# A change to a kernel

A Trainium2 kernel in raw Bass. Each change is traced through the code before it is run; then its result is given, and at the end why.

## The inputs

From the reference program:

~~~python
D_MODEL = 1024
BATCH = 1
SEQ = 1024
DEPTH = 2
N_EVEN = (DEPTH + 1) // 2
N_ODD = DEPTH // 2
LRU_WIDTH = 512
LRU_BLOCKS = 8
LRU_BLOCK = LRU_WIDTH // LRU_BLOCKS
LRU_CONV = 4
LRU_C = 8.0
MLA_HEADS = 8
Q_LORA = 256
KV_LORA = 128
QK_NOPE = 64
QK_ROPE = 32
V_HEAD = 64
ROPE_THETA = 10000.0
Q_BLOCK = 128
EVEN_IN = 2 * LRU_WIDTH + Q_LORA + KV_LORA + QK_ROPE
EVEN_MIX = LRU_WIDTH + MLA_HEADS * V_HEAD
M_HEADS = 4
M_QK = 128
M_V = 256
M_CHUNK = 64
GATE_CAP = 15.0
ODD_IN = 2 * M_HEADS * M_QK + 2 * M_HEADS * M_V + 2 * M_HEADS
ODD_MIX = M_HEADS * M_V
D_FF = 2816
FFN_CONV = 3
EPS = 1e-6
kernel_name = "hybrid_rglru_mla_mlstm_convffn"
~~~

The reference program's inputs, by name, type and shape:

~~~text
x: float32 [1, 1024, 1024]
positions: int32 [1, 1024]
e_norm_g: float32 [1, 1024]
e_w_in: float32 [1, 1024, 1440]
e_lru_conv_w: float32 [1, 4, 512]
e_lru_conv_b: float32 [1, 512]
e_lru_w_a: float32 [1, 8, 64, 64]
e_lru_b_a: float32 [1, 8, 64]
e_lru_w_x: float32 [1, 8, 64, 64]
e_lru_b_x: float32 [1, 8, 64]
e_lru_lambda: float32 [1, 512]
e_q_norm_g: float32 [1, 256]
e_w_qb: float32 [1, 256, 768]
e_kv_norm_g: float32 [1, 128]
e_w_kvb: float32 [1, 128, 1024]
e_w_out: float32 [1, 1024, 1024]
o_norm_g: float32 [1, 1024]
o_w_in: float32 [1, 1024, 3080]
o_b_igate: float32 [1, 4]
o_b_fgate: float32 [1, 4]
o_out_norm_g: float32 [1, 1024]
o_w_out: float32 [1, 1024, 1024]
f_norm_g: float32 [2, 1024]
f_w_up: float32 [2, 1024, 5632]
f_conv_w: float32 [2, 3, 5632]
f_conv_b: float32 [2, 5632]
f_w_down: float32 [2, 2816, 1024]
final_norm_g: float32 [1024]
~~~

## The kernel

This version passes the check below. Parts that the changes do not touch are left out, as marked.

~~~python
from contextlib import ExitStack
import numpy as np
import concourse.bass as bass
from concourse import mybir
ALU = mybir.AluOpType
ACT = mybir.ActivationFunctionType
F32 = mybir.dt.float32
F32R = mybir.dt.float32r
I32 = mybir.dt.int32
AX_X = mybir.AxisListType.X
P = 128
D = 1024
S = 1024
HALF = 512
KT = D // P
TT = S // P
# ... lines 17 to 21 left out
HEADS = 8
NOPE, ROPE, VH = 64, 32, 64
# ... lines 24 to 45 left out
STEPS = 7 * FG
# ... lines 47 to 49 left out
XRING = 8
# ... lines 51 to 76 left out
        self.eng, self.sem, self.n, self.shift = eng, sem, 0, 0
# ... lines 78 to 93 left out
def build(nc, wt, xt, pos, par, con, wqb, wkvb, wlru, wg, spill, out):
    with ExitStack() as ctx:
# ... lines 96 to 98 left out
        def sem(name):
            if name not in sems:
                sems[name] = ctx.enter_context(nc.semaphore(name))
            return sems[name]
# ... lines 103 to 120 left out
        small = at("small", c0, [P, 96])
# ... lines 122 to 144 left out
        vtok = at("vtok", sh, [P, TT, HEADS * VH])
# ... lines 146 to 155 left out
        lat = at("lat", x0, [P, 3, S])
# ... lines 157 to 205 left out
            return 20 + k
        vaug = at("vaug", sh, [P, TT, MH, MVA])
        q1 = sh + 33 * KB
        qT = at("qT", q1, [P, MH, S])
        kT = at("kT", q1 + 16 * KB, [P, MH, S])
        m1 = q1 + 32 * KB
        cst = at("cst", m1, [P, MH, MVA])
        mw = at("mw", m1 + 4 * KB + 256, [P, 2, MH * P])
        ginfo = at("ginfo", m1 + 8 * KB + 256, [P, 640])
        gaT = at("gaT", m1 + 10 * KB + 768, [P, P])
        gAT = at("gAT", m1 + 11 * KB + 256, [P, P])
        gMT = at("gMT", m1 + 11 * KB + 768, [P, P])
        gparts = at("gparts", m1 + 10 * KB + 768, [P, P], F32R)
        wgs = at("wgs", q1 + 20 * KB, [P, KT * P])
        wghi = at("wghi", q1 + 24 * KB, [P, KT * P], F32R)
        grow = xnf[0:16, 1, :]
        junk = at("junk", m1 + 12 * KB + 768, [P, MV])
        gz, gt, gsp, ga, gnb = (ginfo[:, a:b] for a, b in ((0, 64), (64, 128), (128, 160), (160, 192), (192, 224)))
        gex = ginfo[:, 224:256]
        m_row, m_next, ml_row = ginfo[0:1, 256:288], ginfo[0:1, 260:292], ginfo[0:1, 292:324]
        g_exp = ginfo[:, 384:512]
        g_row = ginfo[0:1, 512:576]
        g_last = ginfo[0:32, 576:577]
        g_mcol = ginfo[0:32, 577:578]
        gsel = ginfo[:, 580:620]
        msw = at("msw", nw, [P, 2, MH * P])
        mkw = at("mkw", nw + 4 * KB, [P, 2, MH * P])
        mnum = at("mnum", nw + 8 * KB, [P, MH, MVA])
        mtx = at("mtx", nw + 12 * KB + 256, [P, MH * P], F32R)
        mtmp = at("mtmp", nw + 14 * KB + 256, [P, MVA])
        mhn = at("mhn", nw + 15 * KB + 512, [P, MH, MV])
        identr = at("identr", nw + 19 * KB + 512, [P, P], F32R)
        onesr = at("onesr", 104 * KB + C_TRI * 4, [P, P], F32R)
        masksr = at("masksr", 104 * KB + C_MASKQ * 4, [P, P], F32R)
        assert nw + 19 * KB + 512 + P * 4 <= sh
        ident = cons[:, C_ID:C_ID + P]
        ones = cons[:, C_ONE:C_ONE + P]
        tri = cons[:, C_TRI:C_TRI + P]
        maskq = cons[:, C_MASKQ:C_MASKQ + P]
        masks = cons[:, C_MASKS:C_MASKS + P]
        std, rstd = small[:, 0:8], small[:, 8:16]
        eps = small[:, 16:17]
        lcoef, lexp = small[:, 20:24], small[:, 80:84]
        l0, l1, l2, l3 = small[:, 24:28], small[:, 28:32], small[:, 32:36], small[:, 36:40]
        nmax, rsum, rinv = small[:, 40:42], small[:, 84:88], small[:, 44:46]
        mss, mden, mrd, mt2, msd, mrs, msc = (small[:, 48 + 4 * n:52 + 4 * n] for n in range(7))
        one_col = ones[:, 0:1]
        order = [6, 7, 0, 1, 4, 5, 2, 3]
        turns = [(4, 6, 2), (5, 0, 2), (7, 2, 4)]
# ... lines 255 to 260 stand in the diff
            return pars[:, _cols[name] + i:_cols[name] + i + n]
        ps = psum("ps", [P, 8, HALF])
        first_tile_banks = (0, 2, 6)
        halves = [slice(s * HALF, (s + 1) * HALF) for s in range(2)]
        w_landed = [sem(f"w_landed{n}") for n in range(STAGE)]
        w_hi, w_ready, w_used = sem("w_hi"), sem("w_ready"), sem("w_used")
        x_in = [sem(f"landed{k}") for k in range(KT)]
        x_second = [sem(f"x_piece{k}") for k in range(KT)]
        half_done = sem("half_done")
        def block_hi(q):
            return whi[:, 2 + q % 4 // 2, q % 2 * HALF:(q % 2 + 1) * HALF]
        def block_lo(q):
            return wlo[:, 2 + q % 4 // 2, q % 2 * HALF:(q % 2 + 1) * HALF]
        hops = nc.dram_tensor("hops", (FG * P, 7 * HALF), F32, kind="Internal").ap()
        LAYER = {"F0": 0, "F1": 1}
        per_layer = {"b_hi": BLOCKS, "b_ready": BLOCKS, "b_used": BLOCKS, "b_sum": 4 * SF, "ev": 2 * SF, "uv": 5 * SF,
                     "up_read": 4 * PF, "tap": 4 * FT, "conv": 4 * FT, "silu": 2 * FT, "prod": 2 * FT, "h_sum": 4 * FG,
                     "x_hi": STEPS, "x_lo": STEPS, "down": 21, "down_read": 28, "made": 4 * FG, "up_free": SF,
                     "up_landed0": 32 * ((SF + 1) // 2), "up_landed1": 32 * (SF // 2)}
        def counts(L, name):
            return lambda n: (sem(name), LAYER[L] * per_layer[name] + n)
        X11, X21, X22, X12, XT1, XT2, XT4 = range(7)
        XT3 = X12
        WHOLE = 3
        steps = [("A12", X21), ("A11", X11), ("S2", XT2), ("S3", XT3), ("A22", XT4), ("S1", XT1), ("S4", X22)]
        targets = [(0, 0), (0, 0), (0, 1), (4, 1), (4, 0), (4, 1), (0, 1)]
        chain_banks = [(1, 0, 2, 3)] + 4 * [(4, 5, 6, 7)] + 2 * [(1, 0, 2, 3)]
        fresh = (0, 1, 5)
        def up_tile(f):
            return 0 if f == 0 else 2 + 6 * ((f - 1) // 2) + 2 * ((f - 1) % 2)
        def down_tile(k):
            g, j = k // 2, k % 2
            return 2 + 6 * g + (4 if g < FG - 1 else 2) + j
        def up_stage(i):
            return (stage[:, 0, :], stage[:, 1, :]) if i % 2 == 0 else (stage2[0][:, :], stage2[1][:, :])
        def up_quarters(i):
            sg, sv = up_stage(i)
            return sg[:, 0:HALF], sg[:, HALF:1024], sv[:, 0:HALF], sv[:, HALF:1024]
        def x_piece(n):
            return (x_early if n < 2 * XRING else x_late)[n % XRING][:, :]
        def x_landed(L, n):
            before = LAYER[L] * len(range(n % XRING, STEPS, XRING))
            return sem(f"x_piece{n % XRING}"), 16 * (1 + before + n // XRING + 1)
        def raw_landed(L, g, n):
            return sem(f"raw_landed{g}"), 16 * (2 * LAYER[L] + n)
        def pairs_on(k):
            return len(range(k, FG, KT))
        def pair_landed(L, g):
            before = 32 if L == "F0" else 32 + 32 * pairs_on(g % KT) + 16
            return x_in[g % KT], before + 32 * (g // KT + 1)
# ... lines 311 to 458 left out
        def nbase(name, kind):
            before = norms[:norms.index(name)]
            wide = [n for n in before if n not in small_norms]
            return {"sq": sum(len(units(n)) for n in before), "acc": 2 * (KT - 2) * len(wide),
                    "half": 2 * len(before), "piece": 2 * KT * len(wide)}[kind]
# ... lines 464 to 627 left out
                             start=True, stop=True).then_inc(sem("norm_bc"), 1)
# ... lines 629 to 634 left out
        def act_std(act, name, s):
            act.wait_ge(sem("norm_mean"), nbase(name, "half") + s + 1)
            nc.scalar.activation(std[:, 4 * s:4 * s + 4], ps[:, norm_banks[name][s], 0:4], ACT.Sqrt,
                                 bias=eps).then_inc(sem("norm_std"), 1)
# ... lines 639 to 652 left out
        def act_round(act, name, n):
            act.wait_ge(sem("norm_xn"), nbase(name, "piece") + n + 1)
            nc.scalar.copy(ahi[:, n % KT, halves[n // KT]], norm_piece(name, n)).then_inc(sem("norm_hi"), 1)
# ... lines 656 to 660 left out
        def dve_accumulate(dve, name, k, s):
# ... lines 662 to 665 left out
            part = before = sums[:, halves[s]]
            if name in ("n1", "nf"):
                before = ps[:, 0 if (k, s) in ((2, 0), (3, 0)) else 5 + 2 * s, :]
                part = ps[:, 0 if (k, s) in ((1, 0), (2, 0)) else 5 + 2 * s, :]
                if (k, s) == (4, 0):
                    before = sums[:, halves[s]]
                if (k, s) in ((3, 0), (KT - 2, 0), (KT - 2, 1)):
                    part = sums[:, halves[s]]
            nc.vector.tensor_tensor(part, squares[:, 0, halves[s]] if k == 1 else before,
# ... lines 675 to 685 left out
                dve.wait_ge(sem("norm_bc"), nbase(name, "half") + n // KT + 1)
# ... lines 687 to 871 left out
        def act_mlp(act, L, t0, layer, next_norm):
# ... lines 873 to 895 left out
            def evac(n, gv):
# ... lines 897 to 899 left out
                for s in range(2):
# ... lines 901 to 904 left out
                    nc.scalar.copy(buf[:, 2 + s * HALF:2 + (s + 1) * HALF],
# ... lines 906 to 912 left out
            def round_piece(k, n, dst):
                nc.scalar.copy(dst, pieces[place(k, n)][:, :]).then_inc(sem("t_hi"), 1)
# ... lines 915 to 917 left out
            def up_block(q):
# ... lines 919 to 928 left out
                nc.scalar.copy(block_hi(q), src).then_inc(sem("b_hi"), 1)
            def down_block(n):
# ... lines 931 to 938 left out
                nc.scalar.copy(block_hi(UPS + n), step_weights(n)).then_inc(sem("b_hi"), 1)
# ... lines 940 to 944 left out
            def operand_hi(n):
                act.wait_ge(*b_used(UPS - 2 if n < 4 else UPS + n - 3))
                act.wait_ge(*x_landed(L, n))
                nc.scalar.copy(x_hi[n % 4][:, :], x_piece(n)).then_inc(sem("x_hi"), 1)
            def up_step(i):
# ... lines 950 to 955 left out
                nc.scalar.copy(upg[:, 2 + HALF:2 + S], ps[:, 0, :]).then_inc(sem("ev"), 1)
# ... lines 957 to 960 left out
                def first_half():
                    act.wait_ge(*b_used(q + (6 if i else 5)))
                    nc.scalar.copy(upg[:, 2:2 + HALF], ps[:, 0, :]).then_inc(sem("ev"), 1)
# ... lines 964 to 1041 left out
            nc.vector.wait_ge(sem("norm_bc"), nbase("nf", "half") + 2 * s + 1)
# ... lines 1043 to 1291 left out
        def _(pe):
# ... lines 1293 to 1311 left out
                    if n == KT + 5:
                        pe_spread(pe, "n0", 0, diag)
                    if n == 2 * KT:
                        pe_sums(pe, "n0", 1, sq)
                    if n == 2 * KT + 4:
                        pe_spread(pe, "n0", 1, diag)
            def lru_gates(j):
                pe.wait_ge(sem("xc_ready"), j + 1)
                pe.wait_ge(sem("wlfix_in"), j + 1)
                if j == 0:
                    pe.wait_ge(sem("rbc_in"), 2)
                    pe.wait_ge(sem("xr_out"), 4)
                else:
                    pe.wait_ge(sem("lru_r"), j)
                    pe.wait_ge(sem("lru_i"), j)
                for g in range(2):
                    for s in range(2):
                        nc.tensor.matmul(ps[:, 4 + 2 * g + s, :], wlfix[:, j % 2, g * P:(g + 1) * P],
                                         xc[:, s * HALF:(s + 1) * HALF], start=True, stop=True
                                         ).then_inc(sem("lru_pre"), 1)
            pe.wait_ge(sem("idle_in"), 1)
            for _ in range(WARM):
                nc.tensor.matmul(ps[:, 7, 0:P], xnf[:, 0, 0:P], xnf[:, 0, 0:P], start=True, stop=True)
            pe.wait_ge(sem("const_in"), 16)
            raw_tiles()
            m_tile(pe, 3, 3 % RING, (0, 1), lambda s: pe.wait_ge(sem("xr_out"), s + 1))
            lru_gates(0)
            for j in range(2, LRU_T):
                m_tile(pe, 2 * j, 2 * j % RING, (2, 3),
                       lambda s: pe.wait_ge(sem("gt_out"), 1) if j == 2 else pe.wait_ge(sem("xr_out"), 2 * j + s - 1))
                lru_gates(j - 1)
                m_tile(pe, 2 * j + 1, (2 * j + 1) % RING, (0, 1), lambda s: pe.wait_ge(sem("gt_out"), j))
            t = 2 * LRU_T
            m_tile(pe, t, t % RING, (2, 3), lambda s: pe.wait_ge(sem("xr_out"), 2 * LRU_T + s - 1))
            lru_gates(LRU_T - 1)
            m_tile(pe, t + 1, (t + 1) % RING, (0, 1), lambda s: pe.wait_ge(sem("gt_out"), LRU_T))
            for s in range(2):
                pe_sums(pe, "nk", s, sqb)
            pe.wait_ge(sem("lru_r"), LRU_T)
            m_tile(pe, t + 2, (t + 2) % RING, (4, 5))
            for s in range(2):
                pe_spread(pe, "nk", s, diagb)
            pe.wait_ge(sem("lru_i"), LRU_T)
            def latent_sums(s):
                if s == 1:
                    pe.wait_ge(sem("lat_in"), 3)
                    for half in range(2):
                        pe_sums(pe, "nq", half, sqb)
            m_tile(pe, t + 3, (t + 3) % RING, (6, 7), latent_sums)
            for s in range(2):
# ... lines 1362 to 1370 stand in the diff
                if part == 0:
                    pe.wait_ge(sem("wh_in"), h * 2)
                    pe.wait_ge(sem("wh_rest"), h)
                    pe.wait_ge(sem("dve_lat"), 4)
                if part in (0, 3):
                    pe.wait_ge(sem("k_nope"), h * 2 + part // 3)
                else:
                    pe.wait_ge(sem("q_turned"), h * 2 + part)
                s = part % 2
                tok = halves[s]
                if part < 2:
                    for k in range(2):
                        wc = slice(k * P, (k + 1) * P)
                        nc.tensor.matmul(ps[:, bank, :], wh_hi[:, par, wc], lat_hi[:, k, tok], start=(k == 0), stop=False)
                        nc.tensor.matmul(ps[:, bank, :], wh_hi[:, par, wc], lat_lo[:, k, tok], start=False, stop=False)
                        mm = nc.tensor.matmul(ps[:, bank, :], wh_lo[:, par, wc], lat_hi[:, k, tok], start=False,
                                              stop=(k == 1))
                else:
                    mm = nc.tensor.matmul(ps[0:NOPE, bank, :], wk[:, par, :], lat[:, 2, tok], start=True, stop=True)
                mm.then_inc(sem("proj"), 1)
            def project_first(part, bank):
                tok = halves[part % 2]
                if part < 2:
                    for k in range(2):
                        mm = nc.tensor.matmul(ps[:, bank, :], wqb_s[:, k, 0:P], lat[:, k, tok], start=(k == 0),
                                              stop=(k == 1))
                else:
                    mm = nc.tensor.matmul(ps[0:NOPE, bank, :], wkvb_s[:, 0:NOPE], lat[:, 2, tok], start=True, stop=True)
                mm.then_inc(sem("proj"), 1)
            def scores(h, par, k, step):
                qt = order[k]
                if k in (0, 2):
                    pe.wait_ge(sem("qk_lo"), h * 4 + (3 if isinstance(step, int) and step < 2 else 4))
                if not isinstance(step, int) or step >= 2:
                    pe.wait_ge(sem("probs"), step)
                b = 1 + 2 * (k % 2)
                n = (qt + 1) * P
                rows = slice(qt * P, (qt + 1) * P)
                hi, lo = q_hi[par][0:QK, rows], q_lo[par][0:QK, rows]
                for a in range(0, n, HALF):
                    w = min(HALF, n - a)
                    bank = ps[:, b + a // HALF, 0:w]
                    nc.tensor.matmul(bank, hi, k_hi[par][0:QK, a:a + w], start=True, stop=False)
                    nc.tensor.matmul(bank, hi, k_lo[par][0:QK, a:a + w], start=False, stop=False)
                    mm = nc.tensor.matmul(bank, lo, k_hi[par][0:QK, a:a + w], start=False, stop=True)
                mm.then_inc(sem("scores"), 1)
            def transpose(k, step, grp):
                pe.wait_ge(sem("probs"), step + 2)
                for n, (a, w) in enumerate(groups_of(order[k])):
                    pe.wait_ge(sem("pt_read"), grp + n + 1)
# ... lines 1421 to 1424 left out
            def weigh(h, k, step, grp):
# ... lines 1426 to 1428 left out
                for n, (a, w) in enumerate(groups_of(qt)):
                    pe.wait_ge(sem("pt_read"), grp + n + 3)
                    for kb in range(a, a + w):
                        mm = nc.tensor.matmul(o, ptb[:, k % 2, kb * P:(kb + 1) * P],
                                              vtok[:, kb, bass.ds(h * VH, VH)], start=(kb == 0), stop=(kb == qt),
                                              skip_group_check=True)
                mm.then_inc(sem("o"), 1)
            def turn(p, n, last):
                _, first, blocks = turns[n]
                done = max(order.index(b) for b in range(first, first + blocks))
                pe.wait_ge(sem("o_read"), (p * 16 + (8 + done + 1)) + 1)
                if n == 0:
                    pe.wait_ge(sem("k_nope"), p * 4 + (4 if last else 6))
                else:
                    pe.wait_ge(sem("y_read"), p * 3 + n + 1)
                for b in range(blocks):
                    mm = nc.tensor.transpose(ps[:, 0, b * P:(b + 1) * P], opair[:, first + b, :], ident)
                mm.then_inc(sem("yt"), 1)
            fillers = {4: ((0, 0),), 5: ((0, 1), (1, 0)), 6: ((0, 2), (1, 1)), 7: ((0, 3), (1, 2), (1, 3))}
            def out_filler(s, k):
                if (s, k) == (0, 0):
                    pe.wait_ge(w_ready, T_L0_OUT + 1)
                    pe.wait_ge(sem("lru_split"), LRU_T)
                product3(ps[:, 2 + 2 * s, :], slice(k * P, (k + 1) * P), slot_of(T_L0_OUT),
                         (ahi[:, k, :], alo[:, k, :]), k == 0, False, halves[s])
            def head_pair(p, last=False):
                for i in range(16):
                    par, k = i // 8, i % 8
                    step = p * 16 + i
                    grp = p * 24 + (12 * par + groups_before[k])
                    transpose(k, step, grp)
                    j = i + 2
                    if not (last and j >= 16):
                        scores(p * 2 + j // 8, (j // 8) % 2, j % 8, p * 16 + j)
                    if i == 0:
                        pe.wait_ge(sem("y_read"), p * 3 + 1)
                    if k < 4 and not (last and par == 1):
                        project(p * 2 + par + 1, 1 - par, k)
                    if last and par == 1 and k in fillers:
                        for filler in fillers[k]:
                            out_filler(*filler)
                    weigh(p * 2 + par, k, step, grp)
                    for n, (slot, _, _) in enumerate(turns):
                        if par == 1 and slot == k:
                            turn(p, n, last)
            pe.wait_ge(sem("wb_in"), 32)
            pe.wait_ge(sem("kv_normed"), 1)
            for part in (2, 3):
                project_first(part, first_banks[part])
            for c in range(2):
                values(c)
            pe.wait_ge(sem("dve_lat"), 2)
            project_first(1, first_banks[1])
            for c in range(2, 4):
                values(c)
            pe.wait_ge(sem("kpe_ready"), 1)
# ... lines 1485 to 1491 stand in the diff
                head_pair(p)
            head_pair(HEADS // 2 - 1, last=True)
            pe.wait_ge(sem("y_read"), len(turns) * (HEADS // 2 - 1) + 1)
            def last_pair_turned(k, s):
                if k == KT - 1 and s == 0:
                    pe.wait_ge(sem("y_read"), len(turns) * (HEADS // 2) + 1)
            def sums_within(k, s):
                if k == 2 and s == 1:
                    pe_sums(pe, "F0n", 0, sqf)
                if k == 6 and s == 1:
                    pe_spread(pe, "F0n", 0, diagf)
            for s in range(2):
                pe.wait_ge(sem("L0res"), s + 1)
                for k in range(LRU_T, KT):
                    last_pair_turned(k, s)
                    mm = product3(ps[:, 2 + 2 * s, :], slice(k * P, (k + 1) * P), slot_of(T_L0_OUT),
                                  (ahi[:, k, :], alo[:, k, :]), False, k == KT - 1, halves[s])
                mm.then_inc(half_done if s == 0 else w_used, 1)
            for m in range(1, KT):
                m_tile(pe, T_L0_OUT + m, (T_L0_OUT + m) % RING, (2 * (1 - m % 2), 2 * (1 - m % 2) + 1),
                       lambda s: pe.wait_ge(sem("L0res"), 2 * m + s + 1),
                       sums_within if m == KT - 1 else None)
            pe_mlp(pe, "F0", T_FFN0, "n1")
            def gate_product():
                pe.wait_ge(sem("wg_split"), 1)
                for s in range(2):
                    for k in range(KT):
                        wk, tok = slice(k * P, (k + 1) * P), halves[s]
                        nc.tensor.matmul(ps[:, 4 + s, :], wghi[:, wk], ahi[:, k, tok], start=(k == 0), stop=False)
                        mm = nc.tensor.matmul(ps[:, 4 + s, :], wghi[:, wk], alo[:, k, tok], start=False,
                                              stop=(k == KT - 1))
                    mm.then_inc(sem("gates_pe"), 1)
            def gates_turn():
                pe.wait_ge(sem("gates_act"), GATES["g_in"])
                for c in range(TT):
                    mm = nc.tensor.matmul(ps[:, 6, c * 8:(c + 1) * 8], grow[:, c * P:(c + 1) * P], gsel[0:16, 0:8],
                                          start=True, stop=True)
                mm.then_inc(sem("gates_pe"), 1)
            def gates_sum():
                pe.wait_ge(sem("gates_act"), GATES["g_sp"])
                nc.tensor.matmul(ps[:, 5, 0:TT * MH], tri, gsp, start=True, stop=True
                                 ).then_inc(sem("gates_pe"), 1)
            def gates_rows():
                pe.wait_ge(sem("gates_dve"), GATES["g_a"])
                nc.tensor.transpose(ps[0:32, 6, 0:P], ga, ident)
                nc.tensor.transpose(ps[0:32, 6, P:2 * P], gnb, ident).then_inc(sem("gates_pe"), 1)
            def gates_ends():
                pe.wait_ge(sem("gates_dve"), GATES["g_max"])
                nc.tensor.matmul(ps[0:1, 7, 0:32], gAT[0:32, P - 1:P], ident[0:32, 0:32], start=True, stop=True)
                nc.tensor.matmul(ps[0:1, 7, 32:64], g_last, ident[0:32, 0:32], start=True, stop=True
# ... lines 1542 to 1719 left out
                                 start=True, stop=True).then_inc(sem("norm_bc"), 1)
        @block.scalar
        def _(act):
# ... lines 1723 to 1728 left out
            nc.scalar.activation(l1, l0, ACT.Exp).then_inc(sem("lam_exp"), 1)
            def first_hi(r):
                act.wait_ge(w_landed[r % STAGE], 16 * (r // STAGE + 1))
                nc.scalar.copy(whi[:, r, :], stage[:, r % STAGE, :]).then_inc(w_hi, 1)
# ... lines 1733 to 1735 left out
            def spread_read(s):
                act.wait_ge(sem("norm_bc"), nbase("n0", "half") + s + 1)
                nc.scalar.copy(rbc[:, halves[s]], ps[:, norm_banks["n0"][s], :]).then_inc(sem("rbc_in"), 1)
# ... lines 1739 to 1759 left out
            def gate_weights(j):
                if j >= 2:
                    act.wait_ge(sem("lru_pre"), 4 * (j - 1))
                nc.scalar.copy(wlfix[:, j % 2, :], wlru_s[:, j, :]).then_inc(sem("wlfix_in"), 1)
# ... lines 1764 to 1767 left out
            for j in range(LRU_T):
                act.wait_ge(sem("gt_out"), j + 1)
                nc.scalar.activation(lgs[j % 2][:, :], lgs[j % 2][:, :], ACT.Gelu_apprx_tanh).then_inc(sem("gelu"), 1)
                act.wait_ge(sem("lru_pre"), 4 * j + 2)
                if j >= 1:
                    act.wait_ge(sem("lru_sq"), j)
                nc.scalar.activation(lr[:, :], spread_banks(4), ACT.Sigmoid,
                                     bias=lru_par(j, 5)).then_inc(sem("lru_r"), 1)
                act.wait_ge(sem("lru_pre"), 4 * j + 4)
                if j >= 1:
                    act.wait_ge(sem("ylru"), j)
                nc.scalar.activation(li[:, :], spread_banks(6), ACT.Sigmoid,
                                     bias=lru_par(j, 6)).then_inc(sem("lru_i"), 1)
                act.wait_ge(sem("lru_r"), j + 1)
                nc.scalar.activation(lc[:, :], lr[:, :], ACT.Exp, scale=lexp[:, j:j + 1]).then_inc(sem("lru_a"), 1)
                act.wait_ge(sem("lru_a"), j + 1)
                nc.scalar.activation(lr[:, :], lr[:, :], ACT.Tanh, scale=lcoef[:, j:j + 1]).then_inc(sem("lru_u"), 1)
                act.wait_ge(sem("lru_u"), j + 1)
                nc.scalar.activation(ls[:, :], lr[:, :], ACT.Sqrt).then_inc(sem("lru_sq"), 1)
                if j + 2 < LRU_T:
                    gate_weights(j + 2)
                if j == 1:
                    act.wait_ge(sem("lru_const"), 3)
                    nc.scalar.activation(tab[64:128, :], lat[64:128, 1, :], ACT.Sin,
                                         scale=cons[64:128, C_ROPE + 3:C_ROPE + 4]).then_inc(sem("tab_ready"), 1)
            t = 2 * LRU_T
            act.dma_start(wqb_s[:], wqb).then_inc(sem("wb_in"), 16)
            act.wait_ge(sem("lat_in"), 1)
            for s in range(2):
                act_square(act, "nk", 0, s, lat[:, 2, :], sqb)
            for s in range(2):
                act_std(act, "nk", s)
            for k in range(2):
                act.wait_ge(sem("lat_in"), k + 2)
                for s in range(2):
                    act_square(act, "nq", k, s, lat[:, k, :], sqb)
            for s in range(2):
                act_std(act, "nq", s)
            act.wait_ge(sem("wb_in"), 32)
            act.wait_ge(sem("kv_normed"), 1)
            act.wait_ge(sem("lat_in"), 3)
            def head_weights(h, par):
                if not isinstance(h, int) or h >= 2:
                    act.wait_ge(sem("proj"), h * 4 - 4)
                nc.scalar.copy(wh_hi[:, par, :].rearrange("p (n c) -> p n c", n=2),
                               wqb_s[:, :, bass.ds(h * P, P)]).then_inc(sem("wh_in"), 1)
                nc.scalar.copy(wk[:, par, :], wkvb_s[:, bass.ds(h * P, NOPE)]).then_inc(sem("wh_in"), 1)
            head_weights(1, 1)
            act.wait_ge(w_used, T_L0_OUT)
            act.wait_ge(sem("ylru"), LRU_T)
            for j in range(LRU_T):
# ... lines 1819 to 1825 stand in the diff
                if place_ is None and part == 0:
                    act.wait_ge(sem("qk_lo"), h * 4)
                if part < 2:
                    nc.scalar.mul(qf[s][0:NOPE, :], ps[0:NOPE, bank, :], QK_SCALE).then_inc(sem("q_nope"), 1)
                else:
                    nc.scalar.copy(kf[0:NOPE, halves[s]], ps[0:NOPE, bank, :]).then_inc(sem("k_nope"), 1)
            def first_key_hi(s):
                act.wait_ge(sem("k_nope"), s + 1)
                act.wait_ge(sem("kpe_ready"), 1)
                act.wait_ge(w_ready, T_L0_OUT + 1)
                nc.scalar.copy(k_hi[0][0:QK, halves[s]], kf[0:QK, halves[s]]).then_inc(sem("qk_hi"), 1)
            def first_query_hi(n, s):
                act.wait_ge(sem("q_turned"), n + 1)
                act.wait_ge(sem("lru_split"), 2)
                nc.scalar.copy(q_hi[0][0:QK, halves[s]], qf[s][0:QK, :]).then_inc(sem("qk_hi"), 1)
            def exps(k, step):
                n = (order[k] + 1) * P
                act.wait_ge(sem("nmax"), step + 1)
                b = 1 + 2 * (k % 2)
                sc = ps[:, b:b + 2, :].rearrange("p a b -> p (a b)")[:, 0:n]
                nc.scalar.activation(pbuf[:, k % 2, 0:n], sc, ACT.Exp, bias=nmax[:, k % 2:k % 2 + 1],
                                     accum_out=rsum[:, k % 4:k % 4 + 1]).then_inc(sem("probs"), 1)
            def turned(k, step, grp):
                act.wait_ge(sem("o"), step + 1)
                for n, (a, w) in enumerate(groups_of(order[k])):
                    act.wait_ge(sem("pt"), grp + (n + 1))
                    nc.scalar.copy(ptb[:, k % 2, a * P:(a + w) * P],
                                   ps[:, 5 + (group_parity[k] + n) % 2, 0:w * P]).then_inc(sem("pt_read"), 1)
            def y_hi(p, n):
                _, first, blocks = turns[n]
                act.wait_ge(sem("yt"), (p * 3 + (n + 1)) + 1)
                hi = ahi[:, bass.ds(p + LRU_T, 1), first * P:(first + blocks) * P]
                nc.scalar.copy(hi.rearrange("p a b -> p (a b)"),
                               ps[:, 0, 0:blocks * P]).then_inc(sem("y_hi"), 1)
            def head_pair(p, last=False):
                for i in range(16):
                    par, k = i // 8, i % 8
                    if not (last and i == 15):
                        exps((i + 1) % 8, p * 16 + (i + 1))
                    turned(k, p * 16 + i, p * 24 + (12 * par + groups_before[k]))
                    for n, (slot, _, _) in enumerate(turns):
                        if par == 1 and k == min(slot + 1, 7):
                            y_hi(p, n)
                    if k < 4 and not (last and par == 1):
                        nope(p * 2 + par + 1, k)
                    if k == 4 and not last:
                        head_weights(p * 2 + par + 2, par)
            for n, part in enumerate((2, 3)):
# ... lines 1874 to 1879 stand in the diff
            for s in range(2):
                first_key_hi(s)
            values_out(3)
            act.wait_ge(sem("dve_lat"), 2)
            def latent_hi(k):
                act.wait_ge(sem("lru_split"), k + 3)
                nc.scalar.copy(lat_hi[:, k, :], lat[:, k, :]).then_inc(sem("act_hi"), 1)
            first_query_hi(0, 1)
            nope(0, 0, first_banks[0], 3)
            values_out(4)
            latent_hi(0)
            values_out(5)
            latent_hi(1)
            values_out(6)
            first_query_hi(1, 0)
            values_out(7)
            exps(0, 0)
            with act.Fori(0, HEADS // 2 - 1) as p:
                head_pair(p)
            head_pair(HEADS // 2 - 1, last=True)
            act.wait_ge(sem("o"), 8 * HEADS + 2)
            for k in range(KT):
                act.dma_start(hT[:, k, :], xt[k * P:(k + 1) * P, :]).then_inc(x_in[k], 16)
            act_squares(act, "F0n", lambda k, s: act.wait_ge(sem("L0res"), 2 * k + s + 5), 2 * KT - 2)
            act_rounds(act, "F0n")
            act_mlp(act, "F0", T_FFN0, 0, "n1")
            act.dma_start(spill, hT[:, :, :].rearrange("p a b -> p (a b)")).then_inc(sem("spilled"), 16)
            act.dma_start(wgs[:], wg).then_inc(sem("wg_in"), 16)
            act_std(act, "n1", 1)
            for n in range(KT, 2 * KT):
                act_round(act, "n1", n)
            act.wait_ge(sem("wg_in"), 16)
            nc.scalar.copy(wghi[:], wgs[:]).then_inc(sem("wg_hi"), 1)
            hb = half_base(T_L1)
            def head_part(h, qk):
                for s in range(2):
                    if s == 0:
                        act.wait_ge(half_done, hb + 2 * h + qk + 1)
                    else:
                        act.wait_ge(w_used, T_L1 + 2 * h + qk + 1)
                    tok = halves[s]
                    if qk == 0:
                        bank = (first_tile_banks[2] if h == 1 else 0) + s
                        ins = nc.scalar.mul(qT[:, h, tok], ps[:, bank, :], float(MQK) ** -0.5)
                    else:
                        ins = nc.scalar.copy(kT[:, h, tok], ps[:, 2 + s, :])
                    ins.then_inc(sem("l1_read"), 1)
            head_part(0, 0)
            head_part(0, 1)
            act.wait_ge(sem("gates_pe"), GATES["g_mm"])
            nc.scalar.copy(grow, spread_banks(4)[0:16, :]).then_inc(sem("gates_act"), 1)
# ... lines 1931 to 1935 left out
            ch.link(nc.scalar.activation(gex.rearrange("p (c g) -> p c g", c=TT), tv[:, :, MH:2 * MH], ACT.Exp,
# ... lines 1937 to 1943 left out
            nc.scalar.activation(g_exp, g_exp, ACT.Exp).then_inc(sem("gates_act"), 1)
            act.wait_ge(sem("spilled"), 16)
            with act.Fori(0, 2) as n:
                for c in range(TT):
# ... lines 1948 to 1951 left out
                    nc.scalar.copy(vaug[:, c, bass.ds(n * 2, 2), 0:MV],
                                   ps[:, c, :].rearrange("p (h e) -> p h e", h=2)).then_inc(sem("l1_read"), 1)
            def stab(c):
# ... lines 1955 to 1957 left out
                for h in range(MH):
                    nc.scalar.activation(mw[:, c % 2, h * P:(h + 1) * P], ps[:, 0, h * P:(h + 1) * P], ACT.Exp,
# ... lines 1960 to 1976 left out
            def gate_raw(m, s):
                gate_done(m, s)
                nc.scalar.copy(gate_place(m, s), gate_bank(4)).then_inc(sem("o_raw"), 1)
# ... lines 1980 to 1982 left out
            def mix_hi(m, s):
                act.wait_ge(sem("y_gated"), s * KT + m + 1)
                nc.scalar.copy(ahi[:, m, halves[s]].rearrange("p (c t) -> p c t", c=4),
# ... lines 1986 to 1990 left out
            for c in range(TT):
# ... lines 1992 to 2014 left out
                nc.scalar.activation(msd, mt2, ACT.Sqrt, bias=eps, scale=1.0 / MV).then_inc(sem("m_sd"), 1)
# ... lines 2016 to 2028 left out
        def _(dve):
# ... lines 2030 to 2034 left out
            nc.vector.memset(eps, EPS).then_inc(sem("zeroed"), 1)
# ... lines 2036 to 2089 left out
            posf, ang = lat[rows, 2, :], lat[rows, 1, :]
# ... lines 2091 to 2165 left out
            def latent(n, t, bank):
                dve.wait_ge(w_used, t + 1)
                nc.vector.tensor_tensor(lat[:, n, :], spread_banks(bank), rbc[:, :], ALU.mult
# ... lines 2169 to 2181 left out
            dve.wait_ge(sem("norm_bc"), nbase("nk", "half") + 2)
            nc.vector.scalar_tensor_tensor(out=lat[:, 2, :], in0=lat[:, 2, :], scalar=pcol("kv_g", 0),
# ... lines 2184 to 2188 left out
            dve.wait_ge(sem("norm_bc"), nbase("nq", "half") + 2)
            for k in range(2):
                nc.vector.scalar_tensor_tensor(out=lat[:, k, :], in0=lat[:, k, :], scalar=pcol("q_g", k),
                                               in1=spread_banks(4), op0=ALU.mult, op1=ALU.mult
                                               ).then_inc(sem("dve_lat"), 1)
# ... lines 2194 to 2200 left out
                half = slice(0, HALF)
                n = s if place_ is None else place_
                dve.wait_ge(sem("q_nope"), h * 2 + (n + 1))
                if place_ is None or n:
                    dve.wait_ge(sem("q_turned"), h * 2 + n)
                nc.vector.scalar_tensor_tensor(out=rt1[a32, half], in0=ps[a32, bank, :], scalar=QK_SCALE,
                                               in1=tab[a32, halves[s]], op0=ALU.mult, op1=ALU.mult)
                ch.link(nc.vector.scalar_tensor_tensor(out=rt2[a32, half], in0=ps[b32, bank, :], scalar=QK_SCALE,
                                                       in1=tab[b32, halves[s]], op0=ALU.mult, op1=ALU.mult))
                nc.vector.tensor_tensor(qf[s][a32, :], rt1[a32, half], rt2[a32, half], ALU.add
                                        ).then_inc(sem("q_turned"), 1)
            def maxima(k, step):
                n = (order[k] + 1) * P
                b = 1 + 2 * (k % 2)
                sc = ps[:, b:b + 2, :].rearrange("p a b -> p (a b)")
                dve.wait_ge(sem("scores"), step + 1)
                if not isinstance(step, int) or step >= 1:
                    dve.wait_ge(sem("probs"), step)
                ch.link(nc.vector.tensor_tensor(sc[:, n - P:n], sc[:, n - P:n], maskq, ALU.add))
                nc.vector.tensor_reduce(nmax[:, k % 2:k % 2 + 1], sc[:, 0:n], AX_X, ALU.max,
                                        negate=True).then_inc(sem("nmax"), 1)
            def outputs(p, par, k, step):
                dve.wait_ge(sem("probs"), step + 2)
                ch.link(nc.vector.reciprocal(rinv[:, k % 2:k % 2 + 1], rsum[:, k % 4:k % 4 + 1]))
                dve.wait_ge(sem("o"), step + 3)
                if par == 0:
                    dve.wait_ge(sem("yt"), p * 3 + 1)
                nc.vector.tensor_scalar(opair[:, order[k], par * VH:(par + 1) * VH],
                                        ps[:, 7, 0:VH],
                                        rinv[:, k % 2:k % 2 + 1], None, ALU.mult).then_inc(sem("o_read"), 1)
            def y_lo(p, n):
                _, first, blocks = turns[n]
                tok = slice(first * P, (first + blocks) * P)
                dve.wait_ge(sem("y_hi"), p * 3 + (n + 1))
                hi = ahi[:, bass.ds(p + LRU_T, 1), tok].rearrange("p a b -> p (a b)")
                lo = alo[:, bass.ds(p + LRU_T, 1), tok].rearrange("p a b -> p (a b)")
                nc.vector.tensor_tensor(lo, ps[:, 0, 0:blocks * P], hi.bitcast(F32), ALU.subtract
                                        ).then_inc(sem("y_read"), 1)
            def head_pair(p, last=False):
                for i in range(16):
                    par, k = i // 8, i % 8
                    if not (last and i >= 14):
                        maxima((i + 2) % 8, p * 16 + (i + 2))
                    if k < 2 and not (last and par == 1):
                        rotate(p * 2 + par + 1, k)
                    outputs(p, par, k, p * 16 + i)
                    for n, (slot, _, _) in enumerate(turns):
                        if par == 1 and k == min(slot + 1, 7):
                            y_lo(p, n)
            for n, s in enumerate((1, 0)):
# ... lines 2251 to 2261 stand in the diff
            ch.leave(HEADS // 2 - 1)
            head_pair(HEADS // 2 - 1, last=True)
            dve_out(dve, ch, "L0", T_L0_OUT, 32, "F0n", "f_g0")
            dve_norm(dve, ch, "F0n", "f_g0")
            dve_mlp(dve, ch, "F0", T_FFN0, 0, "n1", "o_g")
            dve.sem_inc(sem("L1res"), 4)
            dve_diagonal(dve, ch, "n1", 1, diag)
            for n in range(KT, 2 * KT):
                if n >= KT + 1:
                    dve_rest(dve, "n1", n - 1)
                dve_piece(dve, "n1", "o_g", n)
            dve_rest(dve, "n1", 2 * KT - 1)
            dve.wait_ge(sem("wg_hi"), 1)
            wg_raw, wg_parts = (w[:].rearrange("p (k c) -> p k c", k=KT) for w in (wgs, wghi))
            nc.vector.tensor_tensor(gsel[0:16, 0:8], ident[0:16, 0:8], ident[0:16, 8:16], ALU.add)
            nc.vector.tensor_tensor(gsel[0:64, 8:40], ident[0:64, 0:32], ident[0:64, 32:64], ALU.add)
            nc.vector.tensor_tensor(wg_parts[:, :, 8:16], wg_raw[:, :, 0:8], wg_parts[:, :, 0:8].bitcast(F32),
                                    ALU.subtract).then_inc(sem("wg_split"), 1)
            dve.wait_ge(sem("gates_pe"), GATES["g_pre"])
            nc.vector.tensor_tensor(gz, ps[:, 6, 0:8 * TT], pcol("gate_b", 0, 8 * TT), ALU.add
                                    ).then_inc(sem("gates_dve"), 1)
            dve.wait_ge(sem("gates_pe"), GATES["g_cum"])
            tv = gt.rearrange("p (c g) -> p c g", c=TT)
            nc.vector.scalar_tensor_tensor(out=ga.rearrange("p (c g) -> p c g", c=TT), in0=tv[:, :, 0:MH],
                                           scalar=GATE_CAP, in1=ps[:, 5, 0:32].rearrange("p (c g) -> p c g", c=TT),
                                           op0=ALU.mult, op1=ALU.add).then_inc(sem("gates_dve"), 1)
            nc.vector.tensor_copy(gnb, ps[:, 5, 0:32]).then_inc(sem("gates_dve"), 1)
            dve.wait_ge(sem("gates_pe"), GATES["g_turned"])
            ch.link(nc.vector.tensor_copy(gaT[0:32, :], ps[0:32, 6, 0:P]))
            nc.vector.tensor_tensor_scan(gAT[0:32, :], gaT[0:32, :], gaT[0:32, :], -BIG, ALU.max, ALU.max
                                         ).then_inc(sem("gates_dve"), 1)
            nc.vector.tensor_copy(g_last, ps[0:32, 6, 2 * P - 1:2 * P]).then_inc(sem("gates_dve"), 1)
            dve.wait_ge(sem("gates_pe"), GATES["g_rows"])
            nc.vector.memset(ginfo[0:1, 256:260], 0.0)
            ch.link(nc.vector.tensor_copy(g_row, ps[0:1, 7, 0:64]))
            for h in range(MH):
                ch.add(nc.vector.tensor_tensor_scan(m_next[:, h::MH], g_row[:, h:32:MH], g_row[:, 32 + h:64:MH], 0.0,
                                                    ALU.max, ALU.subtract))
            ch.wait(ch.n)
            nc.vector.tensor_tensor(ml_row, m_row, g_row[:, 0:32], ALU.max).then_inc(sem("gates_dve"), 1)
            dve.wait_ge(sem("gates_pe"), GATES["g_spread"])
            ch.link(nc.vector.tensor_copy(g_mcol, ps[0:32, 7, 64:65]))
            ch.link(nc.vector.tensor_copy(gz, ps[:, 7, 128:192]))
            nc.vector.tensor_scalar(gMT[0:32, :], gAT[0:32, :], g_mcol, None, ALU.max).then_inc(sem("gates_dve"), 1)
            dve.wait_ge(sem("gates_pe"), GATES["g_M"])
            m_tok = ps[:, 7, 256:288]
            nc.vector.tensor_tensor(g_exp[:, 0:32], gz[:, 0:32], m_tok, ALU.subtract)
            nc.vector.tensor_tensor(g_exp[:, 32:64], gnb, m_tok, ALU.subtract)
            nc.vector.tensor_tensor(g_exp[:, 64:96], ga, gz[:, 32:64], ALU.subtract)
# ... lines 2311 to 2534 left out
~~~

## The check

Each version is built for the chip and then run in the instruction-level simulator with its race detector on. The run must end, and the outputs must be finite and agree with the reference within bounds. A version can fail by a data race, a semaphore race, a deadlock, NaN or inf, wrong values, a read of memory that it has not written, or a refusal by the build. The simulator fills memory that was never written with NaN and refuses most reads of bytes that still belong to an earlier tile.

## Change 1, to the kernel above

~~~diff
--- before.py
+++ after.py
@@ -255,6 +255,7 @@
         groups_before = [sum(1 if q < 4 else 2 for q in order[:k]) for k in range(TT)]
         group_parity = [g % 2 for g in groups_before]
         first_banks = (7, 4, 2, 3)
+        value_banks = (0, 1, 5, 0, 6, 5, 0, 6)
         def groups_of(qt):
             return [(a, min(4, qt + 1 - a)) for a in range(0, qt + 1, 4)]
         def pcol(name, i, n=1):
@@ -1362,9 +1363,10 @@
                 pe_spread(pe, "nq", s, diagb)
             wv = wkvb_s[:, :].rearrange("p (h e) -> p h e", h=HEADS)[:, :, NOPE:NOPE + VH]
             def values(c):
-                if c >= 2:
-                    pe.wait_ge(sem("v_read"), c - 1)
-                nc.tensor.matmul(ps[:, 0 + c % 2, :], lat[:, 2, c * P:(c + 1) * P], wv,
+                before = [n for n in range(c) if value_banks[n] == value_banks[c]]
+                if before:
+                    pe.wait_ge(sem("v_read"), before[-1] + 1)
+                nc.tensor.matmul(ps[:, value_banks[c], :], lat[:, 2, c * P:(c + 1) * P], wv,
                                  start=True, stop=True).then_inc(sem("v_mm"), 1)
             def project(h, par, part):
                 bank = 0
@@ -1485,7 +1487,6 @@
             project_first(0, first_banks[0])
             for c in range(4, TT):
                 values(c)
-            pe.wait_ge(sem("v_read"), TT)
             for i in range(2):
                 scores(0, 0, i, i)
             with pe.Fori(0, HEADS // 2 - 1) as p:
@@ -1819,7 +1820,7 @@
                 nc.scalar.copy(ahi[:, j, :], ylru[:, j, :]).then_inc(sem("act_hi"), 1)
             def values_out(c):
                 act.wait_ge(sem("v_mm"), c + 1)
-                nc.scalar.copy(vtok[:, c, :], ps[:, 0 + c % 2, :]).then_inc(sem("v_read"), 1)
+                nc.scalar.copy(vtok[:, c, :], ps[:, value_banks[c], :]).then_inc(sem("v_read"), 1)
             def nope(h, part, bank=0, place_=None):
                 s = part % 2
                 act.wait_ge(sem("proj"), h * 4 + ((part if place_ is None else place_) + 1))
@@ -1874,6 +1875,7 @@
                 nope(0, part, first_banks[part], n)
             for c in range(2):
                 values_out(c)
+            nc.scalar.activation(small[:, 90:91], eps, ACT.Exp)
             act.wait_ge(sem("kpe_ready"), 1)
             nope(0, 1, first_banks[1], 2)
             values_out(2)
@@ -2251,11 +2253,10 @@
                 rotate(0, s, first_banks[s], n)
             dve.wait_ge(sem("proj"), 4)
             for k in range(2):
+                maxima(k, k)
                 dve.wait_ge(sem("act_hi"), LRU_T + k + 1)
                 nc.vector.tensor_tensor(lat_lo[:, k, :], lat[:, k, :], lat_hi[:, k, :].bitcast(F32), ALU.subtract
                                         ).then_inc(sem("dve_lat"), 1)
-            for i in range(2):
-                maxima(i, i)
             with dve.Fori(0, HEADS // 2 - 1) as p:
                 ch.enter(p, 36)
                 head_pair(p)
~~~

### Trace

1. The hunks in order:
 - `value_banks = (0, 1, 5, 0, 6, 5, 0, 6)` is a new tuple of PSUM banks.
 - `values(c)` on PE writes `value_banks[c]`, and its `v_read` wait is now computed from the last user of that bank.
 - `pe.wait_ge(sem("v_read"), TT)` before the first two `scores` is removed.
 - `values_out(c)` on ScalarE reads `value_banks[c]` into `vtok`.
 - ScalarE gains an Exp from `eps` (`small` column 16) into `small[:, 90:91]`, with no increment.
 - VectorE interleaves `maxima(k, k)` with the two `lat_lo` subtractions, which touches `nmax`, `scores`, `probs`, `act_hi` and `dve_lat`.

2. The `values` waits by hand:
 - c=0 uses bank 0, c=1 bank 1 and c=2 bank 5, none with a wait.
 - c=3 uses bank 0 and waits `v_read` 1.
 - c=4 uses bank 6 with no wait.
 - c=5 uses bank 5 and waits 3. c=6 uses bank 0 and waits 4. c=7 uses bank 6 and waits 5.
 Each threshold is the previous user of that bank plus one. `values_out` runs c=0 to 7 in order on ScalarE, so value n+1 of `v_read` means chunk n was copied. Reader and writer use the same tuple. Each output is 8*64 = 512 fp32, one bank.

3. Does `values(2)` overwrite live data in bank 5? The last printed reader is VectorE's `nq` scaling, `in1=spread_banks(4)`, which covers banks 4 and 5 and increments `dve_lat` twice. PE executes `pe.wait_ge(sem("dve_lat"), 2)` and `project_first(1, 4)` before `values(2)`. Both reads have finished by then.

4. Does `values(4)` overwrite live data in bank 6? `m_tile(pe, t + 3, ..., (6, 7))` filled it. PE waits `kpe_ready` 1 and issues `project_first(0)` into bank 7 before `values(4)`. The rope read of that tile is in left-out lines. `first_key_hi(s)` reads both token halves of `kf` after the same single `kpe_ready`, so that signal stands for both halves. `nq` uses banks 4 and 5. Bank 6 is free on the printed evidence.

5. Bank overlap with `first_banks = (7, 4, 2, 3)`: the values use banks 0, 1, 5 and 6, which is disjoint. No first projection shares a bank with a value chunk.

6. The removed wait and the first scores. `scores(0,0,0,0)` has qt=6 and n=896, so it writes 512 columns of bank 1 and 384 of bank 2. `scores(0,0,1,1)` has n=1024 and writes banks 3 and 4.
 - Bank 1 held chunk 1. PE has passed `v_read` 5 in `values(7)`, so `values_out(1)` is done.
 - Banks 2 and 3 were read by `nope(0,2)` and `nope(0,3)`, ahead of `values_out(0)` on ScalarE. The Trainium skill's PSUM page states that the ScalarE queue is strict FIFO, and increments attached to engine instructions fire on completion.
 - Bank 4 was read by `nope(0,1)`, before `values_out(2)`, and by `rotate(0,1)`. The latter gives `q_turned` 1, needed by `first_query_hi(0,1)`. `scores` at k=0 waits `qk_lo` 3, the two keys plus that query half. The `qk_lo` producer is left out, but the order of the `*_hi` copies supports this count.

7. Who now guards the last readers of banks 0, 5 and 6, chunks 6, 5 and 7? The first later writers are `transpose` at step 0 (banks 5 and 6) and `project` (bank 0). `transpose` begins with `pe.wait_ge(sem("probs"), 2)`. On ScalarE `exps(0,0)` and `exps(1,1)` come after `values_out(7)`, so `probs` 2 implies all eight copies. `project` follows that transpose on PE.

8. Who guards `vtok` for `weigh`? Its first call also comes after `probs` 2, plus `pt_read` waits. The kernel already relies on a later increment covering an earlier unsignalled write: the `gsel` writes are published by `wg_split`. The data is in place.

9. Bank 7 for `weigh`: it was read by `nope(0,0)`, before `values_out(4)`, and by `rotate(0,0)`, which precedes `maxima(0,0)` and so `nmax` 1 and `probs` 2. Closed by the same `probs` wait.

10. Can the new VectorE order deadlock?
 - `maxima(0,0)` waits `scores` 1. PE needs `values(7)` with `v_read` 5, plus `qk_lo` 3.
 - ScalarE reaches `values_out(4)` using `proj` 4, `q_turned` 1 and earlier signals; both rotations precede `maxima(0,0)`.
 - VectorE then waits `act_hi` 5, from `latent_hi(0)`, ahead of `exps(0,0)`.
 - `maxima(1,1)` waits `scores` 2 and `probs` 1. `probs` 1 comes from `act.sem_inc(sem("probs"), 1)` at the start of the ScalarE section; `exps(0,0)` needs `nmax` 1, already given. The path to it passes `latent_hi(1)` and `first_query_hi(1,0)`, which needs `q_turned` 2, also given.
 - `lat_lo` for k=1 waits `act_hi` 6, then `dve_lat` is 4.
 - PE asks for `dve_lat` 4 only in `project`, after two scores and `probs` 2, neither of which depends on it.
 No cycle appears. `lru_split` producers are left out; nothing printed ties them to these subtractions.

11. Chain counts: each `maxima` makes one `ch.link`, so still two before `ch.enter(p, 36)`. The subtractions carry `dve_lat` and not the chain. The shift constants are unaffected.

12. Is something overwritten too early by the new order? `exps(0,0)` may write `pbuf[:, 0]` while VectorE reads `lat[:, 0, :]` and writes `lat_lo`; formerly `nmax` 1 came after both subtractions. A clash needs `pbuf` to overlay `lat`, `lat_hi` or `lat_lo`. The addresses of `pbuf` and `lat_lo` are left out, so this stays open. `lat_hi` and `lat_lo` are read by every later `project` with `part < 2`, so neither can share with `pbuf`. No printed line puts `pbuf` over `lat[:, 0:2]`. The matching `project` readers still wait `dve_lat` 4.

13. The new Exp. Column 90 lies inside `[P, 96]`. The printed fields end at 88 (`rsum` is 84:88), so no named field covers it. `eps` is written under `zeroed` and already read by `act_std`. The result is exp(1e-6), finite and unread. SBUF to SBUF, fp32, is legal for ScalarE. Its neighbours do not touch that column. It would bring the exp table in early, a timing matter.

14. Weighing: bank reuse, removed wait, `vtok` and order all close on printed lines. The riskiest new access is step 0's `transpose` and `weigh` after the lost `v_read` 8, closed by `pe.wait_ge(sem("probs"), step + 2)`. A residual doubt remains over a hidden overlay of `pbuf`. The forecast is a pass.

Verdict before the run: it passes the check (chance of passing: 82 in 100).

### Result

The version passed the check. It also gave the right result on a Trainium2 chip.

## Why change 1 passed

A near version failed with a data race:

~~~text
PsumBankConflict: PSUM bank conflict (core 0): DVE READ(ps) and the earlier PE WRITE(ps) both use PSUM bank 5, partitions 0-31, and nothing orders them: the earlier instruction is PE instruction #668 and engine DVE is only synchronized with PE instructions through #664.
Prior Instruction I-3743 :  PE Matmult out=[dt.float32@ps_set+2560:[[4096, 128], [1, 512]]] in=[dt.float32@wkvb_s_97_set+64:[[1024, 128], [128, 8], [1, 64]], dt.float32@lat_91_set+2176:[[3072, 128], [1, 128]]] start_tensor_calc=True stop_tensor_calc=True tile_size=(128, 128) tile_position=(0, 0)  update:S[v_mm]++1
[cut]
~~~

From that version to this one:

~~~diff
--- before.py
+++ after.py
@@ -256,5 +256,5 @@
         group_parity = [g % 2 for g in groups_before]
         first_banks = (7, 4, 2, 3)
-        value_banks = (0, 5, 6)
+        value_banks = (0, 1, 5, 0, 6, 5, 0, 6)
         def groups_of(qt):
             return [(a, min(4, qt + 1 - a)) for a in range(0, qt + 1, 4)]
@@ -1364,7 +1364,8 @@
             wv = wkvb_s[:, :].rearrange("p (h e) -> p h e", h=HEADS)[:, :, NOPE:NOPE + VH]
             def values(c):
-                if c >= 3:
-                    pe.wait_ge(sem("v_read"), c - 2)
-                nc.tensor.matmul(ps[:, value_banks[c % 3], :], lat[:, 2, c * P:(c + 1) * P], wv,
+                before = [n for n in range(c) if value_banks[n] == value_banks[c]]
+                if before:
+                    pe.wait_ge(sem("v_read"), before[-1] + 1)
+                nc.tensor.matmul(ps[:, value_banks[c], :], lat[:, 2, c * P:(c + 1) * P], wv,
                                  start=True, stop=True).then_inc(sem("v_mm"), 1)
             def project(h, par, part):
@@ -1820,5 +1821,5 @@
             def values_out(c):
                 act.wait_ge(sem("v_mm"), c + 1)
-                nc.scalar.copy(vtok[:, c, :], ps[:, value_banks[c % 3], :]).then_inc(sem("v_read"), 1)
+                nc.scalar.copy(vtok[:, c, :], ps[:, value_banks[c], :]).then_inc(sem("v_read"), 1)
             def nope(h, part, bank=0, place_=None):
                 s = part % 2
~~~

The tightest place is PSUM bank 5. The `nq` scaling on VectorE reads `spread_banks(4)`, which is banks 4 and 5, and each of its two instructions increments `dve_lat`. In this version, chunk 1 goes to bank 1 and chunk 2 is the first to use bank 5. PE issues `values(2)` only after `pe.wait_ge(sem("dve_lat"), 2)`, so both reads are complete.

The near version used `value_banks[c % 3]` with `(0, 5, 6)`, which put chunk 1 in bank 5. `values(1)` stands before the `dve_lat` wait and had no `v_read` wait of its own. The message confirms that chunk: output offset 2560 = 5*512, and `lat` offset 2176 = 2*1024 + 1*128. The message does not give the VectorE instruction; it is likely the `nq` scaling.

The message states the deciding rule: accesses by two engines to one bank and quadrant must be ordered. The Trainium skill's PSUM page says the same of the chip, where a collision raises an error and can corrupt data.

Later reuse is held by `before[-1] + 1`: chunk 3 waits for 1, chunk 5 for 3, chunk 6 for 4 and chunk 7 for 5.

The trace in hindsight. The forecast was right. Step 3 decided it: it found the `nq` reader of bank 5 and the `dve_lat` 2 wait before `values(2)`. Step 2's thresholds recount correctly. 

Step 4 rested partly on left-out lines, since the rope read of bank 6 is not printed and `kpe_ready` was taken to stand for both halves. Steps 6 and 10 relied on the unseen producers of `qk_lo` and `lru_split`. Step 12 left a `pbuf` overlay open, and step 13 could check only the printed fields of `small`. The simulator pass shows no race or deadlock from these in the simulated program. The chip run was also right, but one correct run does not prove the absence of a race there.

To carry over. When PSUM banks are reassigned among matmul chunks, find for each bank's first new use the previous reader on another engine, and check that the matmul is issued after a wait for that reader; a wait that covers only reuse among the chunks does not order that first use.
